# A change to a kernel

A Trainium2 kernel in raw Bass. Each change is traced through the code before it is run; then its result is given, and at the end why.

## The inputs

From the reference program:

~~~python
D_MODEL = 1024
BATCH = 1
SEQ = 1024
DEPTH = 1
MLSTM_HEADS = 4
MLSTM_HEAD_DIM = 256
MLSTM_WIDTH = MLSTM_HEADS * MLSTM_HEAD_DIM
MLSTM_CHUNK = 64
CONV_WIDTH = 4
ATTN_GROUPS = ((128, 1), (512, 4), (2048, 16))
N_GROUPS = len(ATTN_GROUPS)
HEADS_PER_GROUP = 4
ATTN_HEAD_DIM = 128
ATTN_HEADS = N_GROUPS * HEADS_PER_GROUP
ATTN_QKV_WIDTH = ATTN_HEADS * ATTN_HEAD_DIM
ATTN_OUT_WIDTH = HEADS_PER_GROUP * ATTN_HEAD_DIM
ROPE_DIM = ATTN_HEAD_DIM // 4
ROPE_THETA = 500000.0
EPS = 1e-6
IN_SPLITS = (MLSTM_WIDTH, MLSTM_WIDTH, MLSTM_WIDTH, MLSTM_WIDTH, MLSTM_HEADS, MLSTM_HEADS,
             ATTN_QKV_WIDTH, ATTN_QKV_WIDTH, ATTN_QKV_WIDTH, ATTN_OUT_WIDTH, D_MODEL, D_MODEL)
IN_WIDTH = sum(IN_SPLITS)
kernel_name = 'hybrid_mlstm_dilated_attn_block'
_drawn_inputs = setup_inputs
def setup_inputs(seed: int = 0) -> dict:
    key = jax.random.key(seed)
    ks = jax.random.split(key, 20)
    f32 = jnp.float32
    def nrm(k, shape, s):
        return jax.random.normal(k, shape, f32) * s
    x = nrm(ks[0], (BATCH, SEQ, D_MODEL), 1.0)
    c = nrm(ks[1], (BATCH, D_MODEL), 1.0)
    positions = (jax.random.randint(ks[2], (BATCH, 1), 0, 1024) + jnp.arange(SEQ)[None, :]).astype(jnp.int32)
    w_ada = nrm(ks[3], (DEPTH, D_MODEL, 3 * D_MODEL), D_MODEL ** -0.5)
    b_ada = nrm(ks[4], (DEPTH, 3 * D_MODEL), 0.02)
    g_norm = 1.0 + nrm(ks[5], (DEPTH, D_MODEL), 0.02)
    w_in = nrm(ks[6], (DEPTH, D_MODEL, IN_WIDTH), D_MODEL ** -0.5)
    b_igate = nrm(ks[7], (DEPTH, MLSTM_HEADS), 0.1)
    b_fgate = 3.0 + 3.0 * jax.random.uniform(ks[8], (DEPTH, MLSTM_HEADS), f32)
    w_conv = nrm(ks[9], (DEPTH, CONV_WIDTH, MLSTM_WIDTH), CONV_WIDTH ** -0.5)
    b_conv = nrm(ks[10], (DEPTH, MLSTM_WIDTH), 0.02)
    w_q_mlstm = nrm(ks[11], (DEPTH, MLSTM_HEADS, MLSTM_HEAD_DIM, MLSTM_HEAD_DIM), MLSTM_HEAD_DIM ** -0.5)
    w_k_mlstm = nrm(ks[12], (DEPTH, MLSTM_HEADS, MLSTM_HEAD_DIM, MLSTM_HEAD_DIM), MLSTM_HEAD_DIM ** -0.5)
    g_mlstm_head = 1.0 + nrm(ks[13], (DEPTH, MLSTM_HEADS, MLSTM_HEAD_DIM), 0.02)
    skip_mlstm = 1.0 + nrm(ks[14], (DEPTH, MLSTM_WIDTH), 0.02)
    w_out_mlstm = nrm(ks[15], (DEPTH, MLSTM_WIDTH, D_MODEL), MLSTM_WIDTH ** -0.5)
    w_out_attn = nrm(ks[16], (DEPTH, ATTN_OUT_WIDTH, D_MODEL), ATTN_OUT_WIDTH ** -0.5)
    w_out = nrm(ks[17], (DEPTH, D_MODEL, D_MODEL), D_MODEL ** -0.5)
    g_final = 1.0 + nrm(ks[18], (D_MODEL,), 0.02)
    return {'x': x, 'c': c, 'positions': positions, 'w_ada': w_ada, 'b_ada': b_ada,
            'g_norm': g_norm, 'w_in': w_in, 'b_igate': b_igate, 'b_fgate': b_fgate,
            'w_conv': w_conv, 'b_conv': b_conv, 'w_q_mlstm': w_q_mlstm, 'w_k_mlstm': w_k_mlstm,
            'g_mlstm_head': g_mlstm_head, 'skip_mlstm': skip_mlstm, 'w_out_mlstm': w_out_mlstm,
            'w_out_attn': w_out_attn, 'w_out': w_out, 'g_final': g_final}
def setup_inputs(seed=0):
    import zlib
    import numpy as np
    out = dict(_drawn_inputs(seed))
    spreads = {}
    factors = {'g_norm': 3.55,
     'b_igate': 64.0,
     'b_conv': 5.349,
     'g_mlstm_head': 64.0,
     'skip_mlstm': 24.437,
     'g_final': 8.685}
    for name, (base, spread) in spreads.items():
        noise = np.random.default_rng([zlib.crc32(name.encode()), seed]).standard_normal(out[name].shape)
        drawn = base * np.exp(spread * noise) if base else spread * noise
        out[name] = __import__('jax').numpy.asarray(drawn.astype(out[name].dtype))
    for name, factor in factors.items():
        out[name] = (out[name] * factor).astype(out[name].dtype)
    return out
~~~

## The kernel

This version passes the check below. Parts that the changes do not touch are left out, as marked.

~~~python
from contextlib import ExitStack
import numpy as np
import concourse.bass as bass
from concourse import mybir
F32, F32R, I32 = mybir.dt.float32, mybir.dt.float32r, mybir.dt.int32
ACT, ALU, AX = mybir.ActivationFunctionType, mybir.AluOpType, mybir.AxisListType
P = 128
D = 1024
S = 1024
KT = D // P
HALF = 512
HEADS, DH = 4, 256
NCH = S // P
# ... lines 14 to 17 left out
NEG = -1e30
SCALE = 128.0 ** -0.5
KSCALE = DH ** -0.5
MAIN = 18
CHUNKS = MAIN + 1
FOLD = 2
MERGE0 = HEADS * CHUNKS
XA, VA, OA, QKV, ZA, ZB = 0, 2, 4, 6, 15, 17
# ... lines 26 to 32 stand in the diff
    return 3 if i == 0 else 1
def chunk(i, n):
    return i * CHUNKS + n + (n >= (3 if i == 0 else FOLD))
def fold_chunk(i):
    return i * CHUNKS + (3 if i == 0 else FOLD)
class Steps:
    def __init__(self, eng, sem, turn=0, per_turn=0):
        self.eng, self.sem, self.base, self.per, self.n = eng, sem, turn * per_turn, per_turn, 0
# ... lines 41 to 56 left out
def build(nc, a, out):
    with ExitStack() as top:
        def sem(name):
            return top.enter_context(nc.semaphore(name))
        def sb(name, shape, dt=F32, ctx=top):
            return ctx.enter_context(nc.sbuf_tensor(name, shape, dt))
        def dram(name, shape):
            return nc.dram_tensor(name, shape, F32, kind="Internal").ap()
        ps = top.enter_context(nc.psum_tensor("banks", [P, 8, HALF], F32))
        acc_d = dram("gate_products", [P, D])
# ... lines 67 to 74 left out
        ident = sb("ident", [P, P])
        zero = sb("zero", [P, 1])
# ... lines 77 to 80 left out
        with ExitStack() as ctx:
            raw_lo = sb("raw_lo", [P, KT, D], F32, ctx)
# ... lines 83 to 102 left out
        w_in, um_out = [[sem(f"{n}{b}") for b in range(2)] for n in ("w_in", "um_out")]
        kept = [sem("kept0"), sem("kept1")]
        tile_in = [sem(f"tile_in{k}") for k in range(KT + HEADS)]
        w_split, pool_s, proj = sem("w_split"), sem("pool_split"), sem("proj")
# ... lines 107 to 112 left out
        def first_weights(sp, q):
            if q >= 2:
                sp.wait_ge(w_split, q + 1)
            sp.dma_start(ring["wraw"][:, q % 2, :], a["w_all"][q]).then_inc(w_in[q % 2], 16)
        stages = [setup(nc, a, sem, ps, locals()), mix(nc, a, sem, ps, locals()), merge(nc, a, sem, ps, locals()), finish(nc, a, out, sem, ps, locals())]
# ... lines 118 to 140 left out
RING = [("wraw", [P, 2, D], F32), ("whi", [P, 2, D], F32R), ("wlo", [P, 2, D], F32R)]
SETTING = [
    ("s_wada", [P, NADA, D], F32),
# ... lines 144 to 146 left out
    ("s_x2_hi", [P, D], F32R), ("s_x2_lo", [P, D], F32R),
    ("s_xnT", [P, KT, S], F32), ("s_crow", [P, 3, D], F32), ("s_sq", [P, D], F32),
# ... lines 149 to 154 left out
MIXING = [
# ... lines 156 to 162 left out
    ("sm", [P, 2, 2, 2 * P], F32), ("pT", [P, 2, 2, P], F32), ("nm", [P, 2, 2], F32), ("acc", [P, D], F32), ("part", [P, HALF], F32),
# ... lines 164 to 169 left out
FINISHING = [
    ("m_hi", [P, 2, KT, P], F32R), ("m_lo", [P, 2, KT, P], F32R),
    ("gate", [P, D], F32), ("gf", [P, D], F32),
    ("bg", [P, D], F32), ("ones", [P, P], F32), ("x_rows", [P, 2, D], F32), ("y", [P, 2, D], F32), ("yg", [P, 2, D], F32),
    ("junk", [P, D], F32), ("row_stats", [P, 2, 7], F32),
]
def setup(nc, a, sem, ps, T):
    ident, zero, one, band, diag = T["ident"], T["zero"], T["one"], T["band"], T["diag"]
# ... lines 178 to 181 left out
    wraw, whi, wlo = (T["ring"][n] for n in ("wraw", "whi", "wlo"))
    tile_in, w_in, w_split, pool_s, proj = (T[n] for n in ("tile_in", "w_in", "w_split", "pool_s", "proj"))
    small_in, pos_in, g_ready, x2_split = (T[n] for n in ("small_in", "pos_in", "g_ready", "x2_split"))
    wada, gw_raw, gw_hi, gw_lo, gn, bc, ms, xs, _, x2_hi, x2_lo, xnT, crow, sq = T["setting"].values()
    c_in, gw_in = sem("c_in"), sem("gw_in")
    ada_in = [sem(f"ada_in{j}") for j in range(NADA)]
    ada_used, gw_split, consts, setup_s = sem("ada_used"), sem("gw_split"), T["consts"], sem("pool_setup")
    c_sig, c_silu, x_warm, x_sq, x_var, x_root, x_norm, x_turned, x_kept = \
        (sem(n) for n in ("c_sig", "c_silu", "x_warm", "x_sq", "x_var", "x_root", "x_norm", "x_turned", "x_kept"))
    ms_ready, h_full, h_high, h_low, x2_high, dve_s = (sem(n) for n in ("ms_ready", "h_full", "h_high", "h_low", "x2_high", "dve_setup"))
# ... lines 192 to 206 stand in the diff
            sp.dma_start(wada[:, j % NADA, :], a["w_ada_cols"][j]).then_inc(ada_in[j % NADA], 16)
            if j in (6, 8):
                T["first_weights"](sp, j // 2 - 1)
    def gpsimd(pool):
        nc.gpsimd.memset(zero[:], 0.0).then_inc(setup_s, 1)
        nc.gpsimd.memset(ident[:], 0.0).then_inc(setup_s, 1)
        nc.gpsimd.memset(band[:], 0.0).then_inc(setup_s, 1)
# ... lines 214 to 218 left out
        nc.gpsimd.affine_select(out=ident[:], in_=ident[:], compare_op=ALU.not_equal, fill=1.0, base=0,
# ... lines 220 to 222 left out
        nc.gpsimd.affine_select(out=band[:, P:], in_=band[:, P:], compare_op=ALU.is_ge, fill=NEG, base=0,
                                pattern=[[-1, P]], channel_multiplier=1).then_inc(consts, 1)
        nc.gpsimd.affine_select(out=diag[:], in_=diag[:], compare_op=ALU.is_ge, fill=NEG, base=0,
                                pattern=[[-1, P]], channel_multiplier=1).then_inc(consts, 1)
        nc.gpsimd.memset(starts[:, 0::P], 0.0).then_inc(consts, 1)
        nc.gpsimd.memset(one[:], 1.0).then_inc(consts, 1)
        pool.wait_ge(consts, 6)
# ... lines 230 to 246 stand in the diff
        for b in range(2):
            act.sem_inc(T["kept"][b], 1)
        A = nc.scalar.activation
        act.dma_start(gn[:], a["g_cols"]).then_inc(small_in, 16)
        act.dma_start(bc[:], a["b_cols"]).then_inc(small_in, 16)
# ... lines 252 to 258 stand in the diff
            A(xs[:, 2, 4 * b:4 * b + 4], xs[:, 1, 4 * b:4 * b + 4], ACT.Abs_reciprocal_sqrt).then_inc(x_root, 1)
        def square(t):
            act.wait_ge(tile_in[t], 16)
            if t > BY_ACT[0]:
                act.wait_ge(x_sq, t - BY_ACT[0])
            A(sq[:], x_raw[:, t, :], ACT.Square, accum_out=xs[:, 0, t:t + 1]).then_inc(x_sq, 1)
        def keep_turned(t):
            act.wait_ge(x_turned, t + 1)
            for h in range(2):
                A(xnT[:, 4 * h:4 * h + 4, t * P:(t + 1) * P], ps[:, turn_bank(t) + h, :].rearrange("p (k c) -> p k c", k=4),
                  ACT.Copy).then_inc(x_kept, 1)
        def high(k, part):
            act.wait_ge(ms_ready, k + 1)
            A(h_hi[:, k, part], xnT[:, k, part], ACT.Identity, scale=ms[:, 0, k:k + 1], bias=ms[:, 1, k:k + 1]).then_inc(h_high, 1)
        act.wait_ge(consts, 7)
# ... lines 274 to 290 stand in the diff
        for k in range(KT):
            high(k, slice(0, S) if k else slice(HALF, S))
            act.wait_ge(h_high, k + 2)
            A(xnT[:, k, :], xnT[:, k, :], ACT.Identity, scale=ms[:, 0, k:k + 1], bias=ms[:, 1, k:k + 1]).then_inc(h_full, 1)
        act.wait_ge(w_in[0], 32)
        A(x2_hi[:], wraw[:, 0, :], ACT.Copy).then_inc(x2_high, 1)
    def vector(dve):
        step = Steps(dve, dve_s)
# ... lines 299 to 306 stand in the diff
            var, r, w = xs[:, 1, part], xs[:, 2, part], xs[:, 4, part]
            dve.wait_ge(x_sq, sum(t < 4 * b + 4 for t in BY_ACT))
            v.tensor_scalar(var, xs[:, 0, part], 1.0 / D, EPS, ALU.mult, ALU.add).then_inc(x_var, 1)
            dve.wait_ge(x_root, b + 1)
            for out in (xs[:, 3, part], xs[:, 5, part]):
                step(v.scalar_tensor_tensor(w, r, -0.5, r, ALU.mult, ALU.mult))
                step(v.tensor_tensor(w, w, var, ALU.mult))
                step(v.scalar_tensor_tensor(out, w, 1.5, r, ALU.add, ALU.mult))
                r = out
            for t in range(4 * b, 4 * b + 4):
                v.tensor_scalar(x_raw[:, t, :], x_raw[:, t, :], xs[:, 5, t:t + 1], None, ALU.mult).then_inc(x_norm, 1)
        def modulation(k):
            for j in (2, 1):
# ... lines 320 to 323 left out
                v.tensor_tensor_reduce(crow[:, 2, :], wada[:, n % NADA, :], crow[:, 1, :], 1.0,
                                       bc[:, (j - 1) * KT + k:(j - 1) * KT + k + 1], ALU.mult, ALU.add, ms[:, j, k:k + 1])\
                    .then_inc(ada_used, 1)
            dve.wait_ge(ada_used, 2 * k + 2)
            v.scalar_tensor_tensor(ms[:, 0, k:k + 1], ms[:, 2, k:k + 1], 1.0, gn[:, k:k + 1], ALU.add, ALU.mult).then_inc(ms_ready, 1)
        def square(t):
            dve.wait_ge(tile_in[t], 16)
            step(v.tensor_tensor_reduce(crow[:, 2, :], x_raw[:, t, :], x_raw[:, t, :], 1.0, 0.0, ALU.mult, ALU.add, xs[:, 0, t:t + 1]))
        for b in range(2):
            for t in BY_DVE:
# ... lines 334 to 340 stand in the diff
            if k + 1 < KT:
                modulation(k + 1)
            dve.wait_ge(h_full, k + 1)
            v.tensor_tensor(h_lo[:, k, :], xnT[:, k, :], h_hi[:, k, :].bitcast(F32), ALU.subtract).then_inc(h_low, 1)
        dve.wait_ge(x2_high, 1)
# ... lines 346 to 365 stand in the diff
            for d in range(KT):
                mm = t_.transpose(ps[:, turn_bank(t) + d // 4, (d % 4) * P:(d % 4 + 1) * P], x_raw[:, t, d * P:(d + 1) * P],
                                  ident[:])
            mm.then_inc(x_turned, 1)
        for k in range(KT):
            cols = slice(k * P, (k + 1) * P)
            parts = ((whi[:, 0, cols], wlo[:, 0, cols], ps[:, 0:2, :]), (whi[:, 1, cols], wlo[:, 1, cols], ps[:, 6:8, :]),
                     (gw_hi[:, k, :], gw_lo[:, k, :], ps[0:64, 4:6, :]))
            def by_high(j, h):
                w_hi, w_lo, to = parts[j]
                hi = h_hi[:, k, h * HALF:(h + 1) * HALF]
# ... lines 377 to 388 stand in the diff
                        by_high(j, h)
            else:
                pe.wait_ge(h_high, k + 2)
                for j in range(3):
                    for h in range(2):
                        by_high(j, h)
            pe.wait_ge(h_low, k + 1)
            for j, (w_hi, w_lo, to) in enumerate(parts):
                for h in range(2):
                    mm = t_.matmul(to[:, h, :], w_hi, h_lo[:, k, h * HALF:(h + 1) * HALF], start=False, stop=(k == KT - 1))
                    if k == KT - 1:
                        mm.then_inc(g_ready if j == 2 else proj, 1)
    return {"sync": sync, "gpsimd": gpsimd, "tensor": tensor, "scalar": scalar, "vector": vector}
def three_pass(t_, out, w_hi, w_lo, x_hi, x_lo, first, last):
    t_.matmul(out, w_hi, x_hi, start=first, stop=False)
    t_.matmul(out, w_hi, x_lo, start=False, stop=False)
    return t_.matmul(out, w_lo, x_hi, start=False, stop=last)
def mix(nc, a, sem, ps, T):
    ident, zero, band, diag, h_hi, h_lo = (T[n] for n in ("ident", "zero", "band", "diag", "h_hi", "h_lo"))
    rows_d, r1_d, wi_d, stat_d, coef_d, um_d, ua_d = (T[n] for n in ("rows_d", "r1_d", "wi_d", "stat_d", "coef_d", "um_d", "ua_d"))
    w_in, um_out, kept, w_split, pool_s, proj = (T[n] for n in ("w_in", "um_out", "kept", "w_split", "pool_s", "proj"))
    out_used, masked, p_kept, pv_kept, ua_done, ua_out = (T[n] for n in ("out_used", "masked", "p_kept", "pv_kept", "ua_done", "ua_out"))
    wraw, whi, wlo, qa, num1 = (T["kept_on"][n] for n in ("wraw", "whi", "wlo", "qa", "num1"))
# ... lines 412 to 420 left out
    M0, M1, M2, A0, A1, A2 = (ps[:, b, :] for b in range(2, 8))
# ... lines 422 to 452 left out
    def sync(sp):
        def load(q):
            sp.wait_ge(w_split, q + 1)
            sp.dma_start(wraw[:, q % 2, :], a["w_all"][q]).then_inc(w_in[q % 2], 16)
        def turn_gates():
# ... lines 458 to 463 left out
            sp.dma_start(dec[:].rearrange("p h c -> p (h c)"),
                         wi_d.rearrange("(o h) c -> o (h c)", o=1).broadcast_to([P, HEADS * NCH])).then_inc(dec_in, 16)
        def load_gate(j):
            if j:
                sp.wait_ge(acc_used, j)
            sp.dma_start(part[:], a["w_ada_gate"][j // 2 * P:(j // 2 + 1) * P, j % 2 * HALF:(j % 2 + 1) * HALF]).then_inc(acc_in, 16)
# ... lines 470 to 479 left out
        def spread_weights(i):
            sp.wait_ge(coef_out, i * 16 + 16)
            for g in range(GROUPS):
                if g == 2:
                    sp.wait_ge(pv_kept, i * 12 + 13)
                sp.dma_start(cb[g], coef_d[g:g + 1, :].broadcast_to([P, S])).then_inc(cb_in[g], 16)
# ... lines 486 to 491 left out
        for i in range(HEADS):
            for p in range(CHUNKS):
# ... lines 494 to 500 left out
                if p == (3 if i else 5):
                    sp.dma_start(ew_flat, r1_d[i:i + 1, :].broadcast_to([P, S])).then_inc(e_in, 16)
# ... lines 503 to 513 left out
    def gpsimd(pool):
        pool.wait_ge(x2_split, 1)
        pool.sem_inc(w_split, 1)
        for i in range(HEADS):
            for p in range(3 if i == 0 else 0, CHUNKS + (2 if i == HEADS - 1 else 0)):
# ... lines 519 to 521 left out
                nc.gpsimd.tensor_tensor(wlo[:, hi, :], wraw[:, q % 2, :], whi[:, hi, :].bitcast(F32), ALU.subtract).then_inc(w_split, 1)
    def blocks(g, tile):
        return 2 if (g == 0 and tile > 0) or (g == 1 and tile % 2 == 1) else 1
    def tensor(pe):
        t_ = nc.tensor
        for i in range(0, HEADS):
            def project(n, h):
                pe.wait_ge(w_split, chunk(i, n) + 3)
                pe.wait_ge(kept[h], i * MAIN + n + 1)
                for k in range(KT):
                    mm = three_pass(t_, ps[:, h, :], whi[:, n % 2, k * P:(k + 1) * P], wlo[:, n % 2, k * P:(k + 1) * P],
                                    h_hi[:, k, h * HALF:(h + 1) * HALF], h_lo[:, k, h * HALF:(h + 1) * HALF],
                                    k == 0, k == KT - 1)
                mm.then_inc(proj, 1)
# ... lines 536 to 538 left out
            def project_tokens(n, h):
                pe.wait_ge(w_split, chunk(i, n) + 3)
                w_hi, w_lo = (x2_hi[:], x2_lo[:]) if (i, n) == (0, VA) else (whi[:, n % 2, :], wlo[:, n % 2, :])
# ... lines 542 to 555 left out
                for c in range(4 * h, 4 * h + 4):
                    to = ps[:, TOKEN_BANKS[n // 2 * 2][c // 2], (c % 2) * DH:(c % 2 + 1) * DH]
                    for j in range(KT // 2):
                        k = n % 2 * (KT // 2) + j
                        w = slice(j * DH, (j + 1) * DH)
                        mm = three_pass(t_, to, h_hi[:, k, c * P:(c + 1) * P], h_lo[:, k, c * P:(c + 1) * P],
                                        w_hi[:, w], w_lo[:, w], j == 0, j == KT // 2 - 1)
                mm.then_inc(proj, 1)
            def fold_weights():
                pe.wait_ge(w_split, fold_chunk(i) + 3)
                pe.wait_ge(p_kept, i * 12 + 1)
                pe.wait_ge(pv_kept, i * 12 + 1)
                w_hi, w_lo = (w[:, 0, :].rearrange("p (j e d) -> p j e d", j=2, e=2) for w in (whi, wlo))
                for d in range(2):
                    for e in range(2):
                        cols = slice(d * P, (d + 1) * P)
                        mm = three_pass(t_, A1[:, d * DH:(d + 1) * DH], w_hi[:, 0, e, cols], w_lo[:, 0, e, cols],
                                        w_hi[:, 1, e, :], w_lo[:, 1, e, :], e == 0, e == 1)
                mm.then_inc(proj, 2)
            def head_q():
# ... lines 576 to 579 left out
                for j in range(4):
                    pe.wait_ge(qk_kept, i * 4 + j + 1)
                    e, h = j // 2, j % 2
                    for d in range(2):
                        tok = slice(h * HALF, (h + 1) * HALF)
                        mm = three_pass(t_, (M0, M1)[h], fold[:, 0, d, e * P:(e + 1) * P], fold[:, 1, d, e * P:(e + 1) * P],
                                        xc_hi[:, d, tok], xc_lo[:, d, tok], d == 0, d == 1)
                    mm.then_inc(qk_out, 1)
            def scores_and_keys(c):
# ... lines 589 to 592 left out
                for d in range(2):
                    t_.matmul(M0[:, 0:P], xc[:, d, cs], qm[:, d, cs], start=(d == 0), stop=(d == 1))
                for d in range(2):
                    mm = t_.transpose(M0[:, P + d * P:P + (d + 1) * P], xc[:, d, cs], ident[:])
                mm.then_inc(sk_out, 1)
            def numerator(c):
# ... lines 599 to 603 left out
                mm = t_.matmul(M1[:, 0:DH + 1], sw[:, c % 2, :], v1[:, c, 0:DH + 1], start=True, stop=True)
                for d in range(2) if c else ():
                    mm = t_.matmul(M2[:, 0:DH + 1], qm[:, d, c * P:(c + 1) * P], cst[:, d, :], start=(d == 0), stop=(d == 1))
                mm.then_inc(num_out, 1)
            def state_update(c):
                pe.wait_ge(num_kept, i * 8 + c + 2)
                for d in range(2):
                    mm = t_.matmul((M1, M2)[d][:, 0:DH + 1], kw[:, c % 2, d * P:(d + 1) * P], v1[:, c, 0:DH + 1],
                                   start=True, stop=True)
                mm.then_inc(upd_out, 1)
            def turn_output():
                pe.wait_ge(normed, i + 2)
                for j in range(4):
                    if j == 3:
                        pe.wait_ge(out_used, i * 4 + 5)
                    for c in range(4):
                        mm = t_.transpose((M0, M1, M2, M0)[j][:, c * P:(c + 1) * P],
                                          og[:, 4 * (j % 2) + c, (j // 2) * P:(j // 2 + 1) * P], ident[:])
                    mm.then_inc(out_turned, 1)
            def turn_values(g):
# ... lines 624 to 626 left out
                for j in range(2):
                    for c in range(4):
                        k = 4 * j + c
                        mm = t_.transpose((A1, A2)[j][:, c * P:(c + 1) * P], tn[g % 2][:, k * P:(k + 1) * P], ident[:])
                    mm.then_inc(v_turned, 1)
            def attend(g, x):
                if x == 0:
                    turn_values(g)
                if x < 4:
                    pe.wait_ge(roped, i * 6 + 2 * g + 2)
                    pe.wait_ge(masked, i * 24 + 8 * g + 2 * x + 1)
                    for u in range(2):
                        t, b = 2 * x + u, blocks(g, 2 * x + u)
                        mm = t_.matmul(A0[:, u * 2 * P:u * 2 * P + b * P], qa[:, g % 2, 0, t * P:(t + 1) * P],
                                       qa[:, g % 2, 1, (t + 1 - b) * P:(t + 1) * P], start=True, stop=True)
                    mm.then_inc(score_out, 1)
                if x >= 2:
# ... lines 644 to 646 left out
                    for u in range(2):
                        t, b = 2 * (x - 2) + u, blocks(g, 2 * (x - 2) + u)
                        for j in range(b):
                            mm = t_.matmul(A2[:, u * P:(u + 1) * P], vt[:, t + 1 - b + j, :], pT[:, u, j, :],
                                           start=(j == 0), stop=(j == b - 1))
                    mm.then_inc(pv_out, 1)
                if 1 <= x <= 4:
# ... lines 654 to 656 left out
                    for u in range(2):
                        for j in range(blocks(g, 2 * (x - 1) + u)):
                            mm = t_.transpose(A1[:, (2 * u + j) * P:(2 * u + j + 1) * P],
                                              sm[:, (x - 1) % 2, u, j * P:(j + 1) * P], ident[:])
                    mm.then_inc(p_turned, 1)
            for n in range(2 if i == 0 else 0, MAIN):
# ... lines 663 to 667 left out
                if n == 6 and i == 0:
                    pe.wait_ge(gr_in, 16)
                    t_.transpose(M2[:, 0:P], gr[:], ident[:]).then_inc(hc_turned, 1)
# ... lines 671 to 686 left out
    def scalar(act):
        A = nc.scalar.activation
        act.sem_inc(qk_kept, 2)
        act.sem_inc(pv_kept, 1)
        for i in range(0, HEADS):
            def keep(n, h):
                act.wait_ge(proj, product_done(i, n, h))
                src, fn = ps[:, h if (i, n) != (0, 1) else 6 + h, :], ACT.Copy
                tok = slice(h * HALF, (h + 1) * HALF)
# ... lines 696 to 701 left out
                elif n < QKV:
# ... lines 703 to 705 left out
                    src = ps[:, b:b + 2, :].rearrange("p b (c e) -> p (b c) e", e=DH)
                    dst = tn[h].rearrange("p (c e) -> p c e", e=DH) if n % 2 else (v1, og)[n // OA][:, 4 * h:4 * h + 4, 0:DH]
                elif n < ZA:
                    g, j = (n - QKV) // 3, (n - QKV) % 3
                    dst = stored(tn[g % 2] if j == 2 else qa[:, g % 2, j, :], g, h * HALF, HALF)
# ... lines 711 to 720 left out
            def weights_high(q, to, free):
                act.wait_ge(proj, free)
                act.wait_ge(w_in[q % 2], (q // 2 + 1) * 16)
                A(whi[:, to, :], wraw[:, q % 2, :], ACT.Copy).then_inc(w_high, 1)
# ... lines 725 to 730 left out
            def gate_rows():
                act.wait_ge(gate_read, 1)
                act.wait_ge(small_in, 64)
                A(rows[:, 2, :], ps[32:32 + HEADS, 4:6, :], ACT.Abs, bias=gb[32:32 + HEADS, 1:2]).then_inc(gate_abs, 1)
                A(rows[:, 0, :], ps[0:HEADS, 4:6, :], ACT.Identity, bias=gb[0:HEADS, 0:1]).then_inc(gate_abs, 1)
# ... lines 736 to 747 left out
            def o_sigmoid(h):
                act.wait_ge(summed, i * 4 + h + 3)
                part = og[:, 4 * h:4 * h + 4, :]
                A(part, part, ACT.Sigmoid).then_inc(o_sig, 1)
            def z_sigmoid(n):
# ... lines 753 to 756 left out
                A((tn[1], tn[0], tn[1])[n - ZA], (cv[:], sg[:], szb)[n - ZA], ACT.Sigmoid).then_inc(z_sig, 1)
            def conv_sigmoid(q):
# ... lines 759 to 761 left out
                A(sg[:], cv[:], ACT.Sigmoid).then_inc(conv_sig, 1)
            def xc_high(q):
                act.wait_ge(xc_done, i * 2 + q + 1)
                A(xc_hi[:, q, :], xc[:, q, :], ACT.Copy).then_inc(xc_high_done, 1)
            def fold_high():
                act.wait_ge(proj, fold_done(i))
                A(fold[:, 0].rearrange("p d e -> p (d e)"), A1, ACT.Copy, scale=KSCALE).then_inc(fold_split, 1)
            def head_keep():
                act.wait_ge(ua_done, i + 1)
                for j in range(4):
                    e, h = j // 2, j % 2
                    act.wait_ge(qk_out, i * 4 + j + 1)
                    A(qm[:, e, h * HALF:(h + 1) * HALF], (M0, M1)[h], ACT.Copy).then_inc(qk_kept, 1)
            def head_decays():
                act.wait_ge(hc_turned, 1)
                turned = M2[:, 0:P].rearrange("p (h q c) -> p h q c", h=HEADS, q=4)
                A(hc[:, :, 0, :], turned[:, :, 0, :], ACT.Copy).then_inc(hc_done, 1)
# ... lines 779 to 787 left out
            def inter(c):
# ... lines 789 to 792 left out
                if c:
                    A(hin[:], M2[:, 0:DH + 1], ACT.Copy, scale=hc[:, i, 1, c:c + 1]).then_inc(inter_kept, 1)
# ... lines 795 to 801 left out
            def attend(g, x):
                if x >= 2:
# ... lines 804 to 807 left out
                    A(num[g][:, 2 * P * s:2 * P * (s + 1)], A2[:, 0:2 * P], ACT.Copy).then_inc(pv_kept, 1)
# ... lines 809 to 878 left out
    def vector(dve):
# ... lines 880 to 883 left out
        v.tensor_scalar(row(3), ps[32:32 + HEADS, 4:6, :], gb[32:32 + HEADS, 1:2], 0.0, ALU.add, ALU.min).then_inc(gate_read, 1)
# ... lines 885 to 890 left out
        def gate_sums():
# ... lines 892 to 894 left out
            step(v.tensor_tensor(row(3), row(3), row(2), ALU.subtract))
            step(v.tensor_tensor_scan(row(5), starts[:], row(3), 0.0, ALU.mult, ALU.add))
            step(v.tensor_tensor_scan(row(2), row(3), row(0), 0.0, ALU.add, ALU.max))
            step(v.tensor_tensor(row(4), row(5), row(2), ALU.subtract))
            step(v.tensor_copy(mprev[:, 1:NCH], row(2)[:, P - 1:S - P:P]))
            step(v.tensor_tensor(by_chunk(1), by_chunk(4), mprev[:].unsqueeze(2).broadcast_to([HEADS, NCH, P]), ALU.add))
            v.tensor_copy(wlast[:], row(1)[:, P - 1::P]).then_inc(rows_ready, 1)
            v.tensor_scalar(row(2), row(2), -1.0, None, ALU.mult).then_inc(rows_ready, 1)
            v.tensor_tensor(row(0), row(0), row(5), ALU.subtract).then_inc(rows_ready, 1)
            dve.wait_ge(rows_ready, 3)
            v.tensor_tensor(by_chunk(3), by_chunk(0), by_chunk(4)[:, :, P - 1:P].broadcast_to([HEADS, NCH, P]), ALU.add)\
                .then_inc(rows_ready, 1)
        def rope_angles():
# ... lines 908 to 911 left out
            step(v.tensor_scalar(kk, ang, 1.0 / (2 * PI), 12582912.0, ALU.mult, ALU.add))
            step(v.tensor_scalar(kk, kk, 12582912.0, None, ALU.subtract))
# ... lines 914 to 916 left out
            for c in (c1, c2, c3):
                step(v.scalar_tensor_tensor(ang, kk, -c, ang, ALU.mult, ALU.add))
            v.tensor_scalar(tmp, ang, 3.1415925, -3.1415925, ALU.min, ALU.max).then_inc(rope_arg, 1)
        def gate_part(j):
            k, to = j // 2, acc[:, j % 2 * HALF:(j % 2 + 1) * HALF]
            dve.wait_ge(acc_in, 16 * (j + 1))
            if k:
                dve.wait_ge(acc_used, j - 1)
                v.scalar_tensor_tensor(to, part[:], cc[:, 1, k:k + 1], to, ALU.mult, ALU.add).then_inc(acc_used, 1)
# ... lines 926 to 928 left out
        for i in range(0, HEADS):
# ... lines 930 to 933 left out
            def conv(q):
# ... lines 935 to 938 left out
                step(v.tensor_scalar(cv[:], x[:, 3:3 + S], hp[:, q, 3:4], hp[:, q, 4:5], ALU.mult, ALU.add))
# ... lines 940 to 948 left out
            def xc_low(q):
                dve.wait_ge(xc_high_done, i * 2 + q + 1)
                v.tensor_tensor(xc_lo[:, q, :], xc[:, q, :], xc_hi[:, q, :].bitcast(F32), ALU.subtract).then_inc(xc_split, 1)
            def fold_low():
                dve.wait_ge(fold_split, i * 2 + 1)
                v.scalar_tensor_tensor(fold[:, 1].rearrange("p d e -> p (d e)"), A1, KSCALE,
                                       fold[:, 0].rearrange("p d e -> p (d e)").bitcast(F32), ALU.mult, ALU.subtract).then_inc(fold_split, 1)
            def intra_args():
                dve.wait_ge(e_in, (i + 1) * 16)
                v.tensor_tensor(ew[:], ew[:], band[:, 0:P].unsqueeze(1).broadcast_to([P, NCH, P]), ALU.add).then_inc(e_arg, 1)
            def add_half(n, h):
                dve.wait_ge(kept[h], i * MAIN + n + 2)
                part = (v1, og)[n // OA][:, 4 * h:4 * h + 4, 0:DH]
                v.tensor_tensor(part, part, tn[h].rearrange("p (c e) -> p c e", e=DH), ALU.add).then_inc(summed, 1)
            def rope(n):
# ... lines 964 to 974 left out
                v.tensor_tensor(x, x, rot, ALU.add).then_inc(roped, 1)
# ... lines 976 to 982 left out
            def head_out(c):
                if c == 0:
                    dve.wait_ge(o_sig, i * 2 + 2)
                if c:
                    dve.wait_ge(inter_kept, i * 7 + c)
                    dve.wait_ge(gated, i * 8 + c)
                    v.tensor_tensor(hnb[:], M1[:, 0:DH + 1], hin[:], ALU.add).then_inc(num_kept, 1)
# ... lines 990 to 999 left out
            def state(c):
                dve.wait_ge(upd_out, i * 7 + c + 1)
                for d in range(2):
                    v.scalar_tensor_tensor(cst[:, d, :], cst[:, d, :], dec[:, i, c:c + 1], (M1, M2)[d][:, 0:DH + 1],
                                           ALU.mult, ALU.add).then_inc(state_done, 1)
            def head_norm():
                dve.wait_ge(squares, i * 8 + 8)
                v.tensor_scalar(vr[:, 1, :], vr[:, 0, :], 1.0 / DH, EPS, ALU.mult, ALU.add).then_inc(var_done, 1)
# ... lines 1008 to 1014 left out
                v.tensor_tensor(og[:], og[:], vr[:, 5, :].unsqueeze(2).broadcast_to([P, NCH, DH]), ALU.mult).then_inc(normed, 1)
            def head_scaled():
                for j in range(4):
# ... lines 1018 to 1020 left out
                    v.scalar_tensor_tensor(part, (M0, M1, M2, M0)[j], hp[:, q, 6:7], part, ALU.mult, ALU.add).then_inc(out_used, 1)
# ... lines 1022 to 1031 left out
            def attend(g, x):
# ... lines 1033 to 1036 left out
                if x < 4:
                    dve.wait_ge(score_out, i * 12 + 4 * g + x + 1)
                    v.tensor_copy(small[:, 3:4], zero[:])
                    for u in range(2):
                        t, b = 2 * x + u, blocks(g, 2 * x + u)
                        mask = diag[:] if g == 2 else band[:, (2 - b) * P:2 * P]
                        v.tensor_tensor_reduce(sm[:, x % 2, u, 0:b * P], A0[:, u * 2 * P:u * 2 * P + b * P], mask, SCALE, -3e38,
                                               ALU.add, ALU.max, st[:, g, t, 0:1]).then_inc(masked, 1)
# ... lines 1045 to 1056 left out
            def weigh_groups():
# ... lines 1058 to 1062 left out
                v.tensor_tensor(ex, mx, top.unsqueeze(1).broadcast_to([P, GROUPS, NCH]), ALU.subtract).then_inc(ct_arg, 1)
# ... lines 1064 to 1068 left out
                v.tensor_tensor(wt, ex, cw[:, 3, 2, :].unsqueeze(1).broadcast_to([P, GROUPS, NCH]), ALU.mult).then_inc(cw_done, 1)
# ... lines 1070 to 1141 left out
def merge(nc, a, sem, ps, T):
    h_hi, h_lo, um_d, ua_d, mg_d, zero = (T[n] for n in ("h_hi", "h_lo", "um_d", "ua_d", "mg_d", "zero"))
    w_in, um_out, kept, tile_in, w_split, pool_s, proj = (T[n] for n in ("w_in", "um_out", "kept", "tile_in", "w_split", "pool_s", "proj"))
# ... lines 1145 to 1147 left out
    raw, whi, wlo, qa, mg = (T["kept_on"][n] for n in ("wraw", "whi", "wlo", "qa", "num1"))
# ... lines 1149 to 1156 left out
    def sync(sp):
        ahead = a["w_all"][Q0 + 5:Q0 + 29].rearrange("(t j) p c -> t j p c", j=8)
        def load(l):
            sp.wait_ge(w_split, Q0 + l + 1)
            sp.dma_start(raw[:, l % 2, 0:width(l)], a["w_all"][Q0 + l, :, 0:width(l)]).then_inc(w_in[l % 2], 16)
# ... lines 1162 to 1172 left out
        for t in range(0, KT // 2 - 1):
            for l in range(5, 13):
                sp.wait_ge(w_split, t * 8 + (Q0 + l + 1))
                sp.dma_start(raw[:, l % 2, 0:width(l)], ahead[bass.ds(t, 1), l - 5, :, 0:width(l)].rearrange("o p c -> (o p) c"))\
                  .then_inc(w_in[l % 2], 16)
# ... lines 1178 to 1183 left out
    def gpsimd(pool):
        def split(l, at):
            n = width(l)
            pool.wait_ge(proj, 2 * at + (PROJ0 - 2))
            pool.wait_ge(w_in[l % 2], 8 * at + (8 * (Q0 - l % 2) + 16))
            nc.gpsimd.tensor_tensor(whi[:, l % 2, 0:n], raw[:, l % 2, 0:n], zero[:].broadcast_to([P, n]), ALU.add).then_inc(pool_s, 1)
            pool.wait_ge(pool_s, at + 1)
            nc.gpsimd.tensor_tensor(wlo[:, l % 2, 0:n], raw[:, l % 2, 0:n], whi[:, l % 2, 0:n].bitcast(F32), ALU.subtract)\
              .then_inc(w_split, 1)
# ... lines 1193 to 1199 left out
    def tensor(pe):
        def product(l, at, j, bank_free, k0, kn, x_hi, x_lo, x_done=None):
            pe.wait_ge(w_split, at + (SPLIT0 + 1))
            for h in range(2):
                bank_free(h)
                for k in range(kn):
                    if x_done is not None and h == 0:
                        pe.wait_ge(x_done, k0 + k + 1)
                    mm = three_pass(nc.tensor, ps[:, 2 * j + h, :], whi[:, l % 2, k * P:(k + 1) * P], wlo[:, l % 2, k * P:(k + 1) * P],
                                    x_hi[:, k0 + k, h * HALF:(h + 1) * HALF], x_lo[:, k0 + k, h * HALF:(h + 1) * HALF],
                                    k == 0, k == kn - 1)
                mm.then_inc(proj, 1)
# ... lines 1212 to 1239 left out
    def scalar(act):
        A = nc.scalar.activation
        def sigmoids(m, b, j, at):
            for h in range(2):
                act.wait_ge(proj, 2 * at + (PROJ0 + h + 1))
                A(qa[:, b, j, h * HALF:(h + 1) * HALF], ps[:, 2 * j + h, :], ACT.Sigmoid).then_inc(sig_done, 1)
        def split_high(ks):
            for k in ks:
# ... lines 1248 to 1250 left out
                A(b_hi[:, k, :], b_raw[:, k, :], ACT.Copy).then_inc(b_hi_done, 1)
# ... lines 1252 to 1261 left out
        for k in range(KT):
# ... lines 1263 to 1266 left out
            A(h_hi[:, k, :], raw_lo[:, k, :], ACT.Copy).then_inc(w_hi_done, 1)
        act.wait_ge(merged_half, 4 * KT + 4)
        act.dma_start(mg_d[KT - 1], mg[:]).then_inc(mg_out, 16)
    def vector(dve):
        v = nc.vector
        def merge_tile(m, b, at):
            for h in range(2):
# ... lines 1274 to 1279 left out
                v.tensor_tensor(mg[:, tok], sa, ps[:, 4 + h, :], ALU.mult).then_inc(dve_s, 1)
                v.tensor_tensor(sc, sc, ps[:, 6 + h, :], ALU.mult).then_inc(merged_half, 1)
                dve.wait_ge(dve_s, 2 * m + (h + 1))
                dve.wait_ge(merged_half, 4 * m + (2 * h + 5))
                v.tensor_tensor(mg[:, tok], mg[:, tok], sc, ALU.add).then_inc(merged_half, 1)
        def w_out_low(ks):
            for k in ks:
                dve.wait_ge(w_hi_done, k + 1)
                v.tensor_tensor(h_lo[:, k, :], raw_lo[:, k, :], h_hi[:, k, :].bitcast(F32), ALU.subtract).then_inc(w_lo_done, 1)
        dve.sem_inc(merged_half, 4)
        dve.sem_inc(T["added"], 4)
        for k in range(KB):
            dve.wait_ge(b_hi_done, k + 1)
            v.tensor_tensor(b_lo[:, k, :], b_raw[:, k, :], b_hi[:, k, :].bitcast(F32), ALU.subtract).then_inc(b_lo_done, 1)
# ... lines 1294 to 1301 left out
def finish(nc, a, out, sem, ps, T):
    mg_d, acc_d, w_hi, w_lo, zero = (T[n] for n in ("mg_d", "acc_d", "h_hi", "h_lo", "zero"))
# ... lines 1304 to 1317 left out
    def sync(sp):
# ... lines 1319 to 1323 left out
        sp.dma_start(bg[:], a["b_gate"].broadcast_to([P, D])).then_inc(row_in, 16)
        sp.dma_start(gf[:], a["g_final"].broadcast_to([P, D])).then_inc(row_in, 16)
        for t in range(0, NCH // 2):
            for b in range(2):
                rows = slice((t * 2 + b) * P, (t * 2 + b + 1) * P)
                sp.wait_ge(y_left, t * 2 + b + 1)
                sp.dma_start(out[rows, 0:HALF], y[:, b, 0:HALF]).then_inc(y_out[b], 16)
# ... lines 1331 to 1362 left out
    def tensor(pe):
# ... lines 1364 to 1366 left out
        for h in range(2):
            mm = nc.tensor.matmul(ps[:, 2 + h, :], ones[:], gate[:, h * HALF:(h + 1) * HALF], start=True, stop=True)
        mm.then_inc(gate_out, 1)
        for t in range(0, NCH // 2):
            for b in range(2):
# ... lines 1372 to 1375 left out
                for h in range(2):
                    for k in range(KT):
# ... lines 1378 to 1380 left out
                        mm = three_pass(nc.tensor, ps[:, 2 * b + h, :], m_hi[:, b, k, :], m_lo[:, b, k, :], w_hi[:, k, cols],
# ... lines 1382 to 1384 left out
        A = nc.scalar.activation
# ... lines 1386 to 1436 left out
def kernel(**inputs):
# ... lines 1438 to 1440 left out
    w_in = x["w_in"][0]
# ... lines 1442 to 1503 left out
~~~

## The check

Each version is built for the chip and then run in the instruction-level simulator with its race detector on. The run must end, and the outputs must be finite and agree with the reference within bounds. A version can fail by a data race, a semaphore race, a deadlock, NaN or inf, wrong values, a read of memory that it has not written, or a refusal by the build. The simulator fills memory that was never written with NaN and refuses most reads of bytes that still belong to an earlier tile. The race detector takes semaphore waits and drains, with what follows from them, as order. Queue order serves between TensorE's matmuls and transposes, except in the row-tile case below; on another engine it does not order a compute instruction's write after an earlier compute instruction's read, whatever the distance. It also counts as data races, when nothing orders them, two engines on one PSUM bank and 32-partition quadrant, reads included; two matmuls from different row tiles of one tiling mode into one bank and quadrant; and two Pool instructions in which different Q7 cores both read or both write the same 16 partitions, the cores being counted from each operand's start partition. A wait on an engine's compute instruction covers its earlier compute instructions. Most reads of SBUF or PSUM bytes last written under another tensor's name are refused, padding included.

## Change 1, to the kernel above

~~~diff
--- before.py
+++ after.py
@@ -26,7 +26,7 @@
 TOKEN_BANKS = {VA: (2, 3, 4, 5), OA: (0, 1, 6, 7)}
 AHEAD = 4
 NADA = 5
-BY_DVE = (0, 1, 6, 7)
+BY_DVE = (0, 1, 7)
 BY_ACT = tuple(t for t in range(NCH) if t not in BY_DVE)
 PI = float(np.pi)
 def turned_in(i):
@@ -192,15 +192,15 @@
     def turn_bank(t):
         return 2 + 2 * (t % 3)
     def sync(sp):
-        sp.dma_start(crow[:, 0, :], a["c_row"].broadcast_to([P, D])).then_inc(c_in, 16)
+        sp.dma_start(crow[0:1, 0, :], a["c_row"]).then_inc(c_in, 16)
         sp.dma_start(cc[:, 0, :], a["c_cols"]).then_inc(c_in, 16)
         T["first_weights"](sp, 0)
+        T["first_weights"](sp, 1)
+        sp.dma_start(gw_raw[:], a["w_gates"].rearrange("p (k c) -> p k c", k=KT)).then_inc(gw_in, 16)
         for t in range(NCH):
             sp.dma_start(x_raw[:, t, :], a["x"][t * P:(t + 1) * P, :]).then_inc(tile_in[t], 16)
         for j in range(2 * KT):
             if j == 2:
-                T["first_weights"](sp, 1)
-                sp.dma_start(gw_raw[:], a["w_gates"].rearrange("p (k c) -> p k c", k=KT)).then_inc(gw_in, 16)
                 sp.dma_start(m["hpa"][:], a["head_params"]).then_inc(T["hp_in"], 16)
             if j >= NADA:
                 sp.wait_ge(ada_used, j - NADA + 1)
@@ -230,17 +230,9 @@
         nc.gpsimd.memset(diag[64:128, 0:64], NEG).then_inc(consts, 1)
         pool.wait_ge(consts, 7)
         pool.sem_inc(w_split, 2)
-        def weights(q):
-            pool.wait_ge(w_in[q], 16)
-            nc.gpsimd.tensor_tensor(whi[:, q, :], wraw[:, q, :], zero[:].broadcast_to([P, D]), ALU.add).then_inc(pool_s, 1)
+        for q in range(2):
             pool.wait_ge(pool_s, q + 1)
             nc.gpsimd.tensor_tensor(wlo[:, q, :], wraw[:, q, :], whi[:, q, :].bitcast(F32), ALU.subtract).then_inc(w_split, 1)
-        weights(0)
-        pool.wait_ge(x_norm, NCH)
-        pool.wait_ge(pool_s, 2)
-        nc.gpsimd.tensor_tensor(wlo[:, 1, :], wraw[:, 1, :], whi[:, 1, :].bitcast(F32), ALU.subtract).then_inc(w_split, 1)
-        pool.wait_ge(gw_in, 16)
-        nc.gpsimd.tensor_tensor(gw_hi[:], gw_raw[:], zero[:].unsqueeze(2).broadcast_to([P, KT, 64]), ALU.add).then_inc(gw_split, 1)
         pool.wait_ge(gw_split, 1)
         nc.gpsimd.tensor_tensor(gw_lo[:], gw_raw[:], gw_hi[:].bitcast(F32), ALU.subtract).then_inc(gw_split, 1)
     def scalar(act):
@@ -252,7 +244,7 @@
         act.dma_start(gb[:], a["gate_bias"]).then_inc(small_in, 16)
         act.dma_start(rc[:], a["rope_const"]).then_inc(small_in, 16)
         act.wait_ge(c_in, 32)
-        A(crow[:, 1, :], crow[:, 0, :], ACT.Sigmoid).then_inc(c_sig, 1)
+        A(crow[0:1, 1, :], crow[0:1, 0, :], ACT.Sigmoid).then_inc(c_sig, 1)
         A(cc[:, 1, :], cc[:, 0, :], ACT.Sigmoid).then_inc(c_sig, 1)
         def root(b):
             act.wait_ge(x_var, b + 1)
@@ -274,17 +266,20 @@
         A(xs[:, 2, 7:8], one[:], ACT.Abs_reciprocal_sqrt).then_inc(x_warm, 1)
         act.wait_ge(x_warm, 1)
         act.dma_start(m["szb"][0:ROPE, :].bitcast(I32), a["positions"].partition_broadcast(ROPE)).then_inc(pos_in, 16)
+        for q in range(2):
+            act.wait_ge(w_in[q], 16)
+            A(whi[:, q, :], wraw[:, q, :], ACT.Copy).then_inc(pool_s, 1)
+        act.wait_ge(gw_in, 16)
+        A(gw_hi[:], gw_raw[:], ACT.Copy).then_inc(gw_split, 1)
         for t in BY_ACT:
             square(t)
             if t == NCH // 2 - 1:
                 root(0)
+        act.wait_ge(c_silu, 4)
+        A(crow[:, 1, :], ps[:, 0:2, :].rearrange("p b c -> p (b c)"), ACT.Copy).then_inc(c_silu, 1)
         for t in range(NCH):
-            if t == NCH // 2 - 1:
+            if t == 2:
                 root(1)
-            if t == NCH // 2:
-                act.wait_ge(w_split, 3)
-                act.wait_ge(w_in[1], 16)
-                A(whi[:, 1, :], wraw[:, 1, :], ACT.Copy).then_inc(pool_s, 1)
             keep_turned(t)
         act.wait_ge(x_kept, 2 * NCH)
         high(0, slice(0, HALF))
@@ -299,8 +294,9 @@
         v = nc.vector
         for s, n in ((T["ua_done"], 1), (T["out_used"], 4), (T["masked"], 1)):
             dve.sem_inc(s, n)
+        v.memset(xnT[0:1, 0, 0:P], 1.0).then_inc(c_silu, 1)
         dve.wait_ge(c_sig, 2)
-        v.tensor_tensor(crow[:, 1, :], crow[:, 0, :], crow[:, 1, :], ALU.mult).then_inc(c_silu, 1)
+        v.tensor_tensor(crow[0:1, 1, :], crow[0:1, 0, :], crow[0:1, 1, :], ALU.mult).then_inc(c_silu, 1)
         v.tensor_tensor(cc[:, 1, :], cc[:, 0, :], cc[:, 1, :], ALU.mult).then_inc(c_silu, 1)
         def normalise(b):
             part = slice(4 * b, 4 * b + 4)
@@ -334,7 +330,7 @@
                 if t // 4 == b:
                     square(t)
             normalise(b)
-        dve.wait_ge(c_silu, 2)
+        dve.wait_ge(c_silu, 5)
         dve.wait_ge(small_in, 64)
         modulation(0)
         for k in range(KT):
@@ -346,20 +342,25 @@
         v.tensor_tensor(x2_lo[:], wraw[:, 0, :], x2_hi[:].bitcast(F32), ALU.subtract).then_inc(x2_split, 1)
     def tensor(pe):
         t_ = nc.tensor
-        def keep_busy(n):
+        def keep_busy(n, b):
             for _ in range(n):
-                t_.transpose(ps[:, 0, 0:P], ident[:], ident[:])
+                t_.transpose(ps[:, b, 0:P], ident[:], ident[:])
         pe.sem_inc(proj, 4)
         pe.wait_ge(consts, 1)
-        keep_busy(8)
+        keep_busy(8, 7)
+        pe.wait_ge(c_silu, 3)
+        for h in range(2):
+            mm = t_.matmul(ps[:, h, :], xnT[0:1, 0, 0:P], crow[0:1, 1, h * HALF:(h + 1) * HALF], start=True, stop=True)
+        mm.then_inc(c_silu, 1)
         for t in range(NCH // 2):
             pe.wait_ge(tile_in[t], 16)
-            keep_busy(8)
+            keep_busy(8, 7)
         for t in range(NCH):
             if t == NCH // 2:
+                pe.wait_ge(c_silu, 5)
                 for late in range(NCH // 2, NCH):
                     pe.wait_ge(tile_in[late], 16)
-                    keep_busy(4)
+                    keep_busy(4, 0)
             pe.wait_ge(x_norm, t + 1)
             if t >= 3:
                 pe.wait_ge(x_kept, 2 * t - 4)
@@ -377,12 +378,16 @@
                 t_.matmul(to[:, h, :], w_hi, hi, start=(k == 0), stop=False)
                 t_.matmul(to[:, h, :], w_lo, hi, start=False, stop=False)
             if k == 0:
+                for t in range(5, NCH):
+                    pe.wait_ge(x_kept, 2 * t + 2)
+                    keep_busy(4, 0)
+                pe.wait_ge(ms_ready, 1)
+                keep_busy(4, 0)
                 pe.wait_ge(w_split, 3)
                 pe.wait_ge(h_high, 1)
                 by_high(0, 0)
                 pe.wait_ge(h_high, 2)
                 by_high(0, 1)
-                pe.wait_ge(x_kept, 2 * NCH)
                 for j in (1, 2):
                     pe.wait_ge(*((w_split, 4), (gw_split, 2))[j - 1])
                     for h in range(2):
~~~

### Trace

1. The hunks in order.
   - `BY_DVE` becomes (0, 1, 7), so `BY_ACT` is (2, 3, 4, 5, 6).
   - `sync` loads only `crow[0:1, 0, :]`. The DMAs of `wraw` slot 1 and `gw_raw` move ahead of the x tiles.
   - `gpsimd` loses two high-part writes and the waits on `w_in`, `x_norm` and `gw_in`. It keeps the `wlo` and `gw_lo` writes.
   - `scalar` has a one-row sigmoid, takes all three high parts, and copies PSUM banks 0 and 1 into `crow[:, 1, :]`. `root(1)` moves to t == 2.
   - `vector` sets 128 values of `xnT` row 0 to one, multiplies one row, and waits for `c_silu` 5.
   - `tensor` gets a bank argument in `keep_busy`, a K=1 spreading matmul, a `c_silu` 5 wait, and new filler for k == 0.

2. Square split. ACT squares 2, 3, 4, 5, 6. With `act.wait_ge(x_sq, t - BY_ACT[0])`, tile 3 waits for 1, tile 4 for 2, and tile 6 for 4. The set is contiguous, so each wait names the preceding write of `sq`. DVE's `sum(t < 4 * b + 4 ...)` is 2 for b = 0 and 5 for b = 1. Columns 0, 1 and 7 come from DVE squares passed through `step`, and columns 2 to 6 from ACT. All eight columns of `xs[:, 0]` are written before they are read.

3. Can `c_silu` be met by the wrong increments? DVE gives three: the memset, the `crow` row and `cc`. PE waits for all three and adds the fourth on its second matmul. ACT waits for 4 and adds the fifth. No later increment can occur before its predecessors, so 3, 4 and 5 each have one meaning. The old wait for 2 becomes 5 and also covers `cc`.

4. Spreading matmul operands. `lhsT` is `xnT[0:1, 0, 0:P]`, shape [1, 128], written by `v.memset(..., 1.0)`. `rhs` is `crow[0:1, 1, h * HALF:(h + 1) * HALF]`, shape [1, 512]. Both are fp32 in SBUF at partition 0, and the output is [128, 512] in bank 0, then in bank 1. That is one bank per matmul, the limit the Trainium skill's PSUM page gives. `start=True` on each overwrites, and each output is 1.0 times the row value on all 128 partitions.

5. Row-only load. `a["c_row"].broadcast_to([P, D])` in the passing code fits a one-row source, which fits `crow[0:1, 0, :]`. Its definition is left out. Do rows 1 to 127 of `crow` get read unwritten? The sigmoid and the product use row 0 only. `modulation` reads `crow[:, 1, :]` in full, after `c_silu` 5, when ACT has written all rows from PSUM. Plane 2 is output scratch. Nothing printed reads plane 0 elsewhere.

6. Overwrites around that copy. ACT writes row 0 of `crow` plane 1 while PE had read it; `act.wait_ge(c_silu, 4)` follows both matmuls, since a wait on the second covers the first. DVE's write of the row precedes 3. `keep_turned(0)` later writes `xnT[:, 0:4, 0:128]` over the ones; ACT has passed 4 by then, so the memset and PE's reads are ordered. Bytes of `xnT` being used earlier under another name cannot be seen, as the allocation is left out.

7. PSUM banks before the turn. `keep_busy(8, 7)` writes bank 7 while ACT reads banks 0 and 1, so no bank is shared. `turn_bank` gives 2, 4, 6, 2, 4, 6, 2, 4; tile 2 uses banks 6 and 7, and no filler goes to bank 7 after the t loop begins. At t = 4 PE waits for `c_silu` 5 before `keep_busy(4, 0)`. ACT's read of bank 0 has finished, which also orders the K=1 matmul before that filler regardless of row tiles.

8. The k = 0 filler. It waits for `x_kept` 12, 14 and 16, then `ms_ready` 1, and writes bank 0. The first product there, `by_high(0, 0)`, follows with `start=(k == 0)` true, so the filler is overwritten. The removed wait `x_kept, 2 * NCH` is 16, and the t = 7 trip supplies 16 before banks 6, 7, 4 and 5 are reused. The loop variable `t` is not used by `by_high`. A partial sum cannot be damaged, because none is open in bank 0.

9. High parts on ACT. Slot q: ACT waits for `w_in[q]` 16, writes `whi[:, q]`, and increments `pool_s` to q + 1. Pool waits for that, reads `wraw` and `whi`, writes `wlo`, and raises `w_split` to 3, then 4. Pool no longer waits for `w_in` itself, but ACT's wait leads to `pool_s`. `gw_hi` works alike through `gw_in` and `gw_split` 1, with Pool making it 2. Totals of `pool_s` (2), `w_split` (4) and `gw_split` (2) are as before, so later constants hold. ACT writes F32R in SBUF with Copy, which is legal for the engine.

10. Slot reuse. `first_weights(sp, 2)` overwrites `wraw[:, 0]` after `w_split` 3, which follows ACT's read via `pool_s` 1 and Pool's read. `first_weights(sp, 3)` waits for 4 in the same way. The second increments of `w_in[0]` and `w_in[1]` therefore follow ACT's waits for 16. What of the lost `x_norm` wait? Pool touches no x bytes in those instructions, and PE waits for `x_norm` itself.

11. Progress. ACT reaches `c_silu` 4 after its squares and `root(0)`. `root(0)` needs `x_var` 1, which needs DVE squares 0 and 1 and `x_sq` 2. PE reaches 4 needing only `consts` and DVE's first three increments. ACT keeps tiles 0 and 1, then runs `root(1)`; this needs `x_var` 2, hence `x_sq` 5, already given, and tile 7 from SP. PE's t = 2 and 3 need `x_norm` 3 and 4 from `normalise(0)`, and t = 3 needs `x_kept` 2. At t = 4 PE needs `x_norm` 5, which `root(1)` releases. DVE's `c_silu` 5 wait follows both normalisations and needs ACT only. SP's j = 5 needs `ada_used` 1 from `modulation(0)`, whose first two columns were loaded without waits. The new `ms_ready` 1 wait on PE needs nothing from the k products. No cycle closes.

12. The riskiest new access is the reuse of `xnT` row 0 and of bank 0 around the spread. `act.wait_ge(c_silu, 4)` and PE's `c_silu` 5 wait close them. What remains is the unseen layout and the shape of `c_row`. The forecast is a pass.

Verdict before the run: it passes the check (chance of passing: 86 in 100).

### Result

The version passed the check.

## Why change 1 passed

A near version failed with a data race:

~~~text
RaceCondition: Single-core race (core 0)
READ(whi) without proper synchronization with prior op WRITE(whi) which is Pool instruction #98, but this READ is only synchronized with Pool instructions through #96.
Prior Instruction I-714 :  PL TensorTensor wait:S[w_in0]>=640 out=[dt.float32r@whi_set:[[2048, 128], [1, 1024]]] in=[dt.float32@wraw_set:[[2048, 128], [1, 1024]], dt.float32@zero_set:[[1, 128], [0, 1024]]] op=AluOpType.add  update:S[pool_split]++1
[cut]
~~~

From that version to this one:

~~~diff
--- before.py
+++ after.py
@@ -234,5 +234,5 @@
             pool.wait_ge(pool_s, q + 1)
             nc.gpsimd.tensor_tensor(wlo[:, q, :], wraw[:, q, :], whi[:, q, :].bitcast(F32), ALU.subtract).then_inc(w_split, 1)
-        pool.wait_ge(pool_s, 3)
+        pool.wait_ge(gw_split, 1)
         nc.gpsimd.tensor_tensor(gw_lo[:], gw_raw[:], gw_hi[:].bitcast(F32), ALU.subtract).then_inc(gw_split, 1)
     def scalar(act):
@@ -271,5 +271,5 @@
             A(whi[:, q, :], wraw[:, q, :], ACT.Copy).then_inc(pool_s, 1)
         act.wait_ge(gw_in, 16)
-        A(gw_hi[:], gw_raw[:], ACT.Copy).then_inc(pool_s, 1)
+        A(gw_hi[:], gw_raw[:], ACT.Copy).then_inc(gw_split, 1)
         for t in BY_ACT:
             square(t)
@@ -390,5 +390,5 @@
                 by_high(0, 1)
                 for j in (1, 2):
-                    pe.wait_ge(*((w_split, 4), (gw_split, 1))[j - 1])
+                    pe.wait_ge(*((w_split, 4), (gw_split, 2))[j - 1])
                     for h in range(2):
                         by_high(j, h)
~~~

The easiest thing to break was the count on `pool_s`, because its increments are also counted far beyond setup. ACT now makes all three high parts. It raises `pool_s` only in `for q in range(2)`, so setup leaves it at 2 as before, while `A(gw_hi[:], gw_raw[:], ACT.Copy)` raises `gw_split`. Pool waits for `gw_split` 1 and makes it 2, and PE waits for 2.

The near version put the third increment on `pool_s`, leaving 3. In `merge`, Pool writes `whi`, raises `pool_s`, then runs `pool.wait_ge(pool_s, at + 1)` before reading `whi`. The message shows a write that waited for `w_in0` 640. With `Q0` taken as `MERGE0` = 76 (its own definition is left out), l = 2 and at = 2 give 8 * 2 + 8 * 76 + 16 = 640, and the wait asks for 3. The stray increment already met it, so the read was ordered only through Pool #96, not #98. The pairing with that `wlo` read is likely, since the message does not print the reader.

The rule comes from the message: a Pool read after a Pool write of the same bytes needs a wait or an explicit drain that really covers the write. The spread row is closed separately by `act.wait_ge(c_silu, 4)` and the later waits for `c_silu` 5.

On a chip. No chip run of this version is shown, and a pass in the simulator leaves that open.

The trace in hindsight. The forecast was right. Step 9 decided it: it recounted the setup totals as `pool_s` 2, `w_split` 4 and `gw_split` 2 and noted that later constants depend on them, though it did not follow `pool_s` into `merge`. Steps 3, 6 and 7 close the new `c_silu` chain, and step 11 closes progress.



Step 5 rested on the left-out shape of `c_row`, and step 6 on the left-out allocation of `xnT`. The pass settles both as far as the check goes.

To carry over. When a producer moves to another engine and takes a completion semaphore with it, recount that semaphore's total at the end of the stage against every later stage's constant: one extra increment in setup can satisfy a wait early in `merge`.
